# A change to a kernel

A Trainium2 kernel in Tile. Each change is traced through the code before it is run; then its result is given, and at the end why.

## The inputs

From the reference program:

~~~python
D_MODEL = 1024
BATCH = 1
SEQ = 512
DEPTH = 1
DILATED_GROUPS = ((128, 1), (512, 4), (2048, 16))
N_ATT_GROUPS = 3
ATT_HEADS_PER_GROUP = 4
ATT_HEAD_DIM = 128
ATT_WIDTH = N_ATT_GROUPS * ATT_HEADS_PER_GROUP * ATT_HEAD_DIM
ATT_OUT_WIDTH = ATT_HEADS_PER_GROUP * ATT_HEAD_DIM
ATT_Q_BLOCK = 128
ROPE_THETA = 500000.0
ROPE_DIMS = ATT_HEAD_DIM // 4
MLSTM_HEADS = 4
MLSTM_WIDTH = D_MODEL
MLSTM_HEAD_DIM = MLSTM_WIDTH // MLSTM_HEADS
MLSTM_CHUNK = 64
CONV_WIDTH = 4
D_FF = ((8 * D_MODEL // 3 + 127) // 128) * 128
RMS_EPS = 1e-6
COL_SIZES = (ATT_WIDTH, ATT_WIDTH, ATT_WIDTH, 2 * MLSTM_WIDTH, MLSTM_WIDTH, MLSTM_WIDTH,
             MLSTM_HEADS, MLSTM_HEADS, D_MODEL, D_MODEL)
IN_WIDTH = 3 * ATT_WIDTH + 4 * MLSTM_WIDTH + 2 * MLSTM_HEADS + 2 * D_MODEL
DEPTH_2 = 2
N_MIXERS = 2
N_HEADS = 16
HEAD_DIM = 64
N_KV_HEADS = 4
GROUP = N_HEADS // N_KV_HEADS
IDX_HEADS = 8
IDX_DIM = 64
TOPK_MAX = 256
Q_BLOCK = 128
ROPE_THETA_2 = 10000.0
CONV_WIDTH_2 = 3
def setup_inputs(seed=0):
    out = dict(first_inputs(seed))
    for name, value in second_inputs(seed + 1).items():
        if name != "x":
            out[name + "_2"] = value
    return out
def setup_inputs(seed=0):
    import zlib
    import numpy as np
    out = dict(_drawn_inputs(seed))
    spreads = {}
    factors = {'conv_b': 8.0,
     'mlstm_i_bias': 64.0,
     'ffn2_post_g': 3.201,
     'norm1_g_2': 6.359,
     'norm2_g_2': 8.0,
     'attn_q_norm_g_2': 8.0,
     'attn_k_norm_g_2': 8.0,
     'idx_k_ln_g_2': 8.0,
     'idx_k_ln_b_2': 8.0}
    for name, (base, spread) in spreads.items():
        noise = np.random.default_rng([zlib.crc32(name.encode()), seed]).standard_normal(out[name].shape)
        drawn = base * np.exp(spread * noise) if base else spread * noise
        out[name] = __import__('jax').numpy.asarray(drawn.astype(out[name].dtype))
    for name, factor in factors.items():
        out[name] = (out[name] * factor).astype(out[name].dtype)
    return out
~~~

## The kernel

This version passes the check below. Parts that the changes do not touch are left out, as marked.

~~~python
import math
from contextlib import ExitStack
import numpy as np
import concourse.bass as bass
import concourse.tile as tile
from concourse import mybir
from concourse._compat import with_exitstack
F32 = mybir.dt.float32
F32R = mybir.dt.float32r
BF = mybir.dt.bfloat16
I32 = mybir.dt.int32
AF = mybir.ActivationFunctionType
ALU = mybir.AluOpType
AX = mybir.AxisListType
P = 128
S = 512
D = 1024
ND = D // P
NT = S // P
DFF = 2816
EPS = 1e-6
NEG = -1e30
STAGES = ("ffn1", "mix", "ffn2", "dsa", "ffn3", "conv", "ffn4")
MIX_COLS = {}
# ... lines 25 to 29 left out
DSA_COLS = {"q": 0, "k": 1024, "v": 1280, "qi": 1536, "ki": 2048, "wi": 2112}
C_ID, C_INV, C_PERM, C_ZSEL, C_EXP, C_MASK, C_ROPC, C_ROPS, C_END = (
    0, 128, 130, 258, 458, 714, 1866, 2378, 2890)
C_KEEP = C_PERM
# ... lines 34 to 60 left out
class Weights:
    NRAW, NHL = 3, 4
    def __init__(self, nc, raw_pool, hl_pool, aside_pools, plan):
        self.nc, self.rp, self.hp, self.ap = nc, raw_pool, hl_pool, aside_pools
        self.units = []
        self.chunks = []
        for key, src, kt, cols, subs, aside in plan:
            self.chunks.append((src, kt, cols, len(self.units) + len(subs)))
            for s in subs:
                self.units.append((key, len(self.chunks) - 1, s, aside))
        self.raw = {}
        self.parts = {}
        self.n_load = self.n_split = self.n_take = self.n_done = self.n_ring = 0
        self.pool_lo = False
    def _load(self):
        src, kt, cols, _ = self.chunks[self.n_load]
        t = self.rp.tile([P, kt, cols], F32, tag="raw", name=f"raw{self.n_load}")
        self.nc.sync.dma_start(t, src)
        self.raw[self.n_load] = t
        self.n_load += 1
    def _loads(self):
        whole = 0
        if self.n_split < len(self.units):
            whole = self.units[self.n_split][1]
        else:
            whole = len(self.chunks)
        while self.n_load < min(len(self.chunks), whole + self.NRAW):
            self._load()
    def pump(self, most=None):
        nc = self.nc
        todo = len(self.units) if most is None else most
        while self.n_split < min(len(self.units), self.n_done + 2 * self.NHL) and todo:
# ... lines 93 to 100 left out
            hi, lo = (p.tile(shape, F32R, tag=t, name=f"{t}{self.n_split}") for p, t in pools)
# ... lines 102 to 108 left out
    def take(self, key):
        if self.n_split <= self.n_take:
            self.pump()
        assert self.units[self.n_take][0] == key, (self.units[self.n_take][0], key)
        got = self.parts.pop(self.n_take)
        self.n_take += 1
        return got
    def done(self):
        self.n_ring -= not self.units[self.n_done][3]
        self.n_done += 1
        self.pump()
def chunk_T(key, w, k0, kt, c0, cols, aside=False):
    src = w[k0 * P:(k0 + kt) * P, c0:c0 + cols].rearrange("(k p) c -> p k c", p=P)
    subs = [(0, kt, c, min(c + P, cols)) for c in range(0, cols, P)]
    return (key, src, kt, cols, subs, aside)
def chunk_N(key, w, k0, kt, c0, cols):
    src = w[k0 * P:(k0 + kt) * P, c0:c0 + cols].rearrange("(k p) c -> p k c", p=P)
    subs = [(k, k + 2, 0, cols) for k in range(0, kt, 2)]
    return (key, src, kt, cols, subs, False)
HALVES = ((0, 12), (12, 10))
def plan_out(key, w):
    plan = [chunk_T(key, w, 0, ND, c, 256) for c in range(0, D - 256, 256)]
    plan.append(chunk_T(key, w, 0, ND, D - 256, P))
    return plan + [chunk_T(key, w, k, ND // 2, D - P, P, True) for k in (0, ND // 2)]
def plan_ffn(n, wg, wu, wd, aside=True):
    plan = []
    for t0, nt in HALVES:
# ... lines 136 to 146 left out
def plan_mix(A):
    w = A["w_in"][0]
    C = MIX_COLS
# ... lines 150 to 156 left out
    def qk(n):
        return [chunk_T("mix", w, 0, ND, C["qk"] + o + 256 * n, 256) for o in (0, 1024)]
# ... lines 159 to 171 left out
def plan_dsa(A):
    w = A["attn_w_in_2"][0]
    C = DSA_COLS
    plan = [chunk_T("dsa", w, 0, ND, C["ki"], 72)]
    plan += [chunk_T("dsa", w, 0, ND, C["qi"] + 256 * c, 256) for c in range(2)]
    plan.append(chunk_T("dsa", w, 0, ND, C["k"], 256))
    plan += [chunk_T("dsa", w, 0, ND, C["q"] + 256 * c, 256) for c in range(4)]
    plan.append(chunk_T("dsa", w, 0, ND, C["v"], 256))
    return plan + plan_out("dsa", A["attn_w_out_2"][0])
def plan_conv(A):
    w = A["conv_w_in_2"][0]
    plan = []
    for d in range(0, ND, 2):
        for n in (1, 2, 0):
            plan.append(chunk_T("conv", w, 0, ND, D * n + P * d, 256))
    return plan + plan_out("conv", A["conv_w_out_2"][0])
@with_exitstack
def body(ctx: ExitStack, tc: tile.TileContext, A: dict, consts: bass.AP, out: bass.AP,
# ... lines 190 to 193 left out
    cp = ctx.enter_context(tc.tile_pool(name="cst", bufs=1))
    bp = ctx.enter_context(tc.tile_pool(name="big", bufs=1))
    rawp = ctx.enter_context(tc.tile_pool(name="raw", bufs=Weights.NRAW))
    hlp = ctx.enter_context(tc.tile_pool(name="hl", bufs=Weights.NHL))
    tp = ctx.enter_context(tc.tile_pool(name="tmp", bufs=4))
    sp = ctx.enter_context(tc.tile_pool(name="side", bufs=2))
    sp1 = ctx.enter_context(tc.tile_pool(name="side1", bufs=2))
    cl = ctx.enter_context(tc.tile_pool(name="col", bufs=8))
    pmm = ctx.enter_context(tc.tile_pool(name="pmm", bufs=4, space=bass.MemoryType.PSUM))
    pbg = ctx.enter_context(tc.tile_pool(name="pbg", bufs=1, space=bass.MemoryType.PSUM))
    uniq = [0]
    def nm(s):
        uniq[0] += 1
        return f"{s}_{uniq[0]}"
    def big(tag, dt=F32, shape=(P, S)):
        return bp.tile(list(shape), dt, tag=tag, name=nm(tag))
    def tmp(shape=(P, S), dt=F32):
        return tp.tile(list(shape), dt, tag="t", name=nm("t"))
    def side(tag, shape, dt=F32):
        return sp.tile(list(shape), dt, tag=tag, name=nm(tag))
    def colt(shape=(P, 4)):
        return cl.tile(list(shape), F32, tag="col", name=nm("col"))
    def pm():
        return pmm.tile([P, S], F32, tag="mm", name=nm("mm"))
    def pb(tag):
        return pbg.tile([P, 1024], F32, tag=tag, name=nm(tag))
# ... lines 220 to 225 left out
        elif st in ("ffn3", "ffn4"):
# ... lines 227 to 234 left out
    W = Weights(nc, rawp, hlp, (((sp, "ada_w"), (sp, "ada_w")), ((sp1, "wide"), (sp1, "wide"))), plan)
    xn = {}
    for j in range(NT):
        for h in range(2):
            xn[j, h] = big(f"U{2 * j + h}")
            nc.sync.dma_start(xn[j, h], A["x"][0, P * j:P * (j + 1), S * h:S * (h + 1)])
    cst = cp.tile([P, C_KEEP], F32, tag="cst", name="cst")
    nc.scalar.dma_start(cst, consts[:, 0:C_KEEP])
    ident = cst[:, C_ID:C_ID + P]
    masks = cp.tile([P, 1152], BF, tag="masks", name="masks")
    nc.gpsimd.dma_start(masks, consts[:, C_MASK:C_MASK + 1152])
    dram = ctx.enter_context(tc.tile_pool(name="dram", bufs=1, space=bass.MemoryType.DRAM))
    inv_col, sgn_col = cst[:, C_INV:C_INV + 1], cst[:, C_INV + 1:C_INV + 2]
    W.pump()
    ones = cp.tile([P, P], F32, tag="ones", name="ones")
    nc.vector.memset(ones, 1.0)
    mhalf = cp.tile([P, 4], F32, tag="mhalf", name="mhalf")
    nc.vector.memset(mhalf, -0.5)
# ... lines 253 to 255 left out
    for n in ("ffn1_pre_g", "ffn1_post_g", "mix_pre_g", "mix_post_g", "ffn2_pre_g", "ffn2_post_g",
              "mlstm_head_g", "conv_b", "norm1_g_2", "norm2_g_2", "conv_w_2"):
        a = A[n]
        if n == "conv_w_2":
            a = a[0]
        r = a.shape[0] * a.shape[1] // P
        nc.scalar.dma_start(rowsA[at:at + r, :], a.rearrange("l (r p) -> (l r) p", p=P))
        colA[n] = at
# ... lines 264 to 268 left out
    nc.scalar.dma_start(rowsB[64:72, :], A["c_2"].rearrange("l (r p) -> (l r) p", p=P))
    for i, n in enumerate(("attn_q_norm_g_2", "attn_k_norm_g_2", "idx_k_ln_g_2", "idx_k_ln_b_2")):
        for h in range(2):
            nc.scalar.dma_start(rowsB[72 + i:73 + i, 64 * h:64 * h + 64], A[n])
    gb = cp.tile([P, 1], F32, tag="gb", name="gb")
    nc.vector.memset(gb, 0.0)
    nc.scalar.dma_start(gb[0:4, :], A["mlstm_i_bias"].rearrange("o h -> h o"))
    nc.scalar.dma_start(gb[32:36, :], A["mlstm_f_bias"].rearrange("o h -> h o"))
    cA = cp.tile([P, P], F32, tag="cA", name="cA")
    cB = cp.tile([P, P], F32, tag="cB", name="cB")
    for rows, cols in ((rowsA, cA), (rowsB, cB)):
        ps = pm()
        nc.tensor.transpose(ps[:, :P], rows, ident)
        nc.vector.tensor_copy(cols, ps[:, :P])
    def gcol(n, d, n_cols=1):
        c = colA[n] + d
        return cA[:, c:c + n_cols]
    half_post = {}
    for n in ("ffn1_post_g", "ffn2_post_g"):
        half_post[n] = cp.tile([P, ND], F32, tag="h" + n, name="h" + n)
        nc.vector.tensor_scalar(half_post[n], gcol(n, 0, ND), 0.5, None, op0=ALU.mult)
    X = [big(f"X{d}") for d in range(ND)]
    table = [None]
    def act(o, i, f, **kw):
        want = "nle" if f in (AF.Exp, AF.Ln) else "silu" if f == AF.Silu else "sig" if f == AF.Sigmoid else "sin" if f == AF.Sin else None
        if want is not None and want != table[0]:
            if want == "nle":
                nc.scalar.preload_act_table_set("natural_log_exp_and_others")
            table[0] = want
        nc.scalar.activation(o, i, f, **kw)
    csilu = cp.tile([P, ND], F32, tag="csilu", name="csilu")
    act(csilu, cB[:, 64:72], AF.Silu)
    class Sums:
        def __init__(self):
            self.acc = self.r = None
            self.n = [0, 0]
            self.rest = {}
            self.work = {}
        def square(self, t, h=None):
            c = cols_of(h)
            if self.n[h or 0] == 0:
                self.acc = self.acc or side("acc", (P, S))
                sq = self.acc
            else:
                sq = side("sq", (P, S))
            nc.scalar.activation(sq[:, c], t[:, c], AF.Square)
            for i in (0, 1) if h is None else (h,):
                self.n[i] += 1
            return sq
        def add(self, t, final, eng=None, h=None, sq=None):
            c = cols_of(h)
            sq = sq or self.square(t, h)
            if final:
                self.rest[h] = sq
            elif sq is not self.acc:
                (eng or nc.vector).tensor_tensor(self.acc[:, c], self.acc[:, c], sq[:, c], op=ALU.add)
        def gather(self, h=None):
            ps = pb("B" if h else "A")
            blocks = range(NT) if h is None else range(2 * h, 2 * h + 2)
            rest = {j: self.rest.get(j // 2, self.rest.get(None)) for j in blocks}
            todo = [(j, self.acc, rest[j] is None) for j in blocks]
            todo += [(j, rest[j], True) for j in blocks if rest[j] is not None]
            for i, (j, t, stop) in enumerate(todo):
                nc.tensor.matmul(ps[:, P * j:P * (j + 1)], t[:, P * j:P * (j + 1)], ones, start=i == 0,
                                 stop=stop, skip_group_check=True)
            v, y = colt(), colt()
            c = slice(blocks[0], blocks[-1] + 1)
            nc.vector.tensor_scalar(v[:, c], ps[:, P * blocks[0]:P * blocks[-1] + 1:P], 1.0 / D, EPS,
                                    op0=ALU.mult, op1=ALU.add)
            nc.gpsimd.tensor_tensor(y[:, c], v[:, c], mhalf[:, c], op=ALU.pow)
            self.work[h] = ps, blocks, c, v, y
        def root(self, h=None):
            _, _, c, v, y = self.work[h]
            z = colt()
            self.r = self.r or colt()
            nc.vector.tensor_tensor(z[:, c], y[:, c], y[:, c], op=ALU.mult)
            nc.vector.scalar_tensor_tensor(z[:, c], v[:, c], -0.5, z[:, c], op0=ALU.mult, op1=ALU.mult)
            nc.vector.scalar_tensor_tensor(self.r[:, c], z[:, c], 1.5, y[:, c], op0=ALU.add, op1=ALU.mult)
        def spread(self, h=None):
            ps, blocks = self.work[h][:2]
            for j in blocks:
                nc.tensor.matmul(ps[:, S + P * j:S + P * (j + 1)], self.r[:, j:j + 1].to_broadcast([P, P]),
                                 ident, start=True, stop=True)
            return ps[:, S:2 * S]
    def cols_of(h):
        return slice(0, S) if h is None else slice(256 * h, 256 * h + 256)
    def mm3(ps, whi, wlo, hhi, hlo, start, stop):
        nc.tensor.matmul(ps, whi, hhi, start=start, stop=False)
        nc.tensor.matmul(ps, whi, hlo, start=False, stop=False)
        nc.tensor.matmul(ps, wlo, hhi, start=False, stop=stop)
    side_work = []
    slow_work = []
    deferred = []
    def step():
        todo, deferred[:] = deferred[:], []
        for f in todo:
            f()
        if side_work:
            try:
                next(side_work[0])
            except StopIteration:
                side_work.pop(0)
    def slow_step():
        if slow_work:
            try:
                next(slow_work[0])
            except StopIteration:
                slow_work.pop(0)
    def finish_side():
        while side_work or deferred:
            step()
    def one_T(key, rhs, m=P):
        hi, lo = W.take(key)
        ps = pm()
        n = len(rhs)
        for k in range(n):
            mm3(ps[:m], hi[:, k, :], lo[:, k, :], rhs[k][0], rhs[k][1], k == 0, k == n - 1)
        return ps
    beside = []
    def proj_T(key, n, rhs, evac, group=0, m=P, late=None, got=None, end=None):
        K = len(rhs)
        if group:
            parts = [W.take(key) for _ in range(group)]
            pss = [pm() for _ in range(group)]
            def products(c, ks, h):
                (hi, lo), ps, t = parts[c], pss[c], cols_of(h)
                for k in ks:
                    mm3(ps[:hi.shape[2], t], hi[:, k, :], lo[:, k, :], rhs[k][0][:, t], rhs[k][1][:, t],
                        k == 0, k == K - 1)
# ... lines 398 to 412 left out
            for c, ps in enumerate(pss):
                products(c, range(cut, K), 1)
                if late and c == 0:
                    late.root()
                    W.done()
                    continue
                step()
                if late and c == 1:
                    got(late.spread())
                    evac(0, pss[0])
                evac(c, ps)
                while late and len(deferred) > 1:
                    deferred.pop(0)()
                W.done()
        for c in range(group, n):
            if end and c == n - 1:
                two = [W.take(key), W.take(key)]
                def products(ps, ks, h):
                    t = cols_of(h)
                    for k in ks:
                        (hi, lo), kk = two[k // (K // 2)], k % (K // 2)
                        mm3(ps[:, t], hi[:, kk, :], lo[:, kk, :], rhs[k][0][:, t], rhs[k][1][:, t], k == 0, k == K - 1)
                last_in_halves(products, K, lambda ps, h: evac(c, ps, h), end)
                W.done()
                W.done()
# ... lines 438 to 442 left out
            slow_step()
    def last_in_halves(products, K, evac, sums):
        p0, p1 = pm(), pm()
        products(p0, range(K), 0)
        evac(p0, 0)
        products(p1, range(K // 2), 1)
        sums().gather(0)
        products(p1, range(K // 2, K), 1)
        sums().root(0)
        evac(p1, 1)
    def in_halves(sums, make, between=None):
        todo = between or [lambda: sums.gather(1), lambda: sums.root(1)]
        Rs = big("R")
        for _ in half_maker(sums, make, 0, Rs):
            if todo:
                todo.pop(0)()
        beside.append(lambda: [None for _ in half_maker(sums, make, 1, Rs)])
    def half_maker(sums, make, h, Rs):
        R = sums.spread(h)
        t = cols_of(h)
        nc.scalar.copy(Rs[:, t], R[:, t])
        made = [make(d, h, R, Rs) for d in range(ND)]
        next(made[0])
        for d in range(ND):
            if d + 1 < ND:
                next(made[d + 1])
            next(made[d])
            if d:
                next(made[d - 1], None)
            if d == ND - 1:
                next(made[d], None)
            yield
    def proj_N(key, kt, lhs, evac, mids=()):
        pss = [pm() for _ in range(NT)]
        for k0 in range(0, kt, 2):
            hi, lo = W.take(key)
# ... lines 479 to 481 left out
            for k, j in order:
                ahi, alo = lhs(k, j)
                s, e = k == 0, k == kt - 1
                nc.tensor.matmul(pss[j], ahi, hi[:, k - k0, :], start=s, stop=False)
                nc.tensor.matmul(pss[j], ahi, lo[:, k - k0, :], start=False, stop=False)
                nc.tensor.matmul(pss[j], alo, hi[:, k - k0, :], start=False, stop=e)
                if e and j < len(mids) and mids[j]:
                    mids[j]()
            step()
# ... lines 491 to 495 left out
    def split(hi, lo, src):
        nc.scalar.copy(hi, src)
        nc.vector.tensor_tensor(lo, src, hi.bitcast(F32), op=ALU.subtract)
    def h_tiles():
        return [(big(f"H{d}", F32R), big(f"L{d}", F32R)) for d in range(ND)]
    xs = [None]
    def x_square(d, h=None):
        if d == 0 and not h:
            xs[0] = Sums()
        return xs[0].square(X[d], h)
    def x_done(d, h=None, soon=True, sq=None):
        sq = sq or x_square(d, h)
        xs[0].add(X[d], d == ND - 1 and (soon or h == 1), nc.gpsimd if d < 5 or h is not None else nc.vector, h, sq)
    def gain_only(n):
        H = h_tiles()
        def make(d, h=None):
            hi, lo = H[d]
            g, t = gcol(n, d), cols_of(h)
            nc.scalar.activation(hi[:, t], X[d][:, t], AF.Copy, scale=g)
            return lambda: nc.vector.scalar_tensor_tensor(lo[:, t], X[d][:, t], g, hi.bitcast(F32)[:, t],
                                                          op0=ALU.mult, op1=ALU.subtract)
        return H, make
    def to_sbuf(ps, tag):
        t = big(tag)
        nc.scalar.copy(t, ps)
        return t
    left_over = []
    def times_norm(out, a, d, t, R, Rs):
        if d % 2:
            nc.gpsimd.tensor_tensor(out, a, Rs[:, t], op=ALU.mult)
        else:
            nc.vector.tensor_tensor(out, a, R[:, t], op=ALU.mult)
    def normed(gains, shift):
        H = h_tiles()
        def make(d, h, R, Rs):
            t = cols_of(h)
            hi, lo = H[d]
            xr = tmp()[:, t]
            times_norm(xr, X[d][:, t], d, t, R, Rs)
            yield
            nc.vector.tensor_scalar(xr, xr, gains(d), shift(d), op0=ALU.mult, op1=ALU.add)
            nc.scalar.copy(hi[:, t], xr)
            yield
            nc.vector.tensor_tensor(lo[:, t], xr, hi.bitcast(F32)[:, t], op=ALU.subtract)
        in_halves(xs[0], make, left_over)
        return H
    def ffn(key, H, late, down, end, closing=None):
        R = None
        def got(ps):
            nonlocal R
            R = to_sbuf(ps, "R")
        for half, (t0, nt) in enumerate(HALVES):
            acts = [(big(f"U{2 * i}", F32R), big(f"U{2 * i + 1}", F32R)) for i in range(nt)]
            sil = {}
            def evac(c, ps):
                q, up, i = c // 4, (c % 4) // 2, c % 2
                if not up:
                    s = tmp()
                    if late is not None:
                        nc.vector.tensor_tensor(s, ps, R, op=ALU.mult)
                        act(s, s, AF.Silu)
                    else:
                        act(s, ps, AF.Silu)
                    sil[2 * q + i] = s
                else:
                    s = sil.pop(2 * q + i)
                    nc.vector.tensor_tensor(s, s, ps, op=ALU.mult)
                    if late is not None:
                        nc.gpsimd.tensor_tensor(s, s, R, op=ALU.mult)
                    split(*acts[2 * q + i], s)
            proj_T(key, 2 * nt, H, evac, group=0 if half else 4, late=None if half else late, got=got)
            kh = nt // 2
            def products(ps, parts, ks, h=None):
                t = cols_of(h)
                for k in ks:
                    (hi, lo), kk = parts[k // kh], k % kh
                    mm3(ps[:, t], hi[:, kk, :], lo[:, kk, :], acts[k][0][:, t], acts[k][1][:, t], k == 0, k == nt - 1)
            for dp in range(0, ND - 2, 2):
                pss = [pm(), pm()]
                for part in range(2):
                    for i in range(2):
                        got = {part: W.take(key)}
                        if part and leaving:
                            give(leaving.pop(0))
                        products(pss[i], got, range(part * kh, part * kh + kh))
# ... lines 581 to 584 left out
            for d in (ND - 2, ND - 1):
                if half and end and d == ND - 1:
                    for _ in closing or ():
                        pass
                    got = [W.take(key), W.take(key)]
                    last_in_halves(lambda ps, ks, h: products(ps, got, ks, h), nt,
                                   lambda ps, h: down(half, d, ps, h), end)
                    W.done()
                    W.done()
                    break
                ps = pm()
                for part in range(2):
                    got = {part: W.take(key)}
                    if part and leaving:
                        give(leaving.pop(0))
                    products(ps, got, range(part * kh, part * kh + kh))
# ... lines 601 to 603 left out
                    slow_step()
                    if half and closing:
                        next(closing, None)
    def post_norm(F, sums, gains, more=None):
        def make(d, h, R, Rs):
            t = cols_of(h)
            times_norm(F[d][:, t], F[d][:, t], d, t, R, Rs)
            yield
            nc.vector.scalar_tensor_tensor(X[d][:, t], F[d][:, t], gains(d), X[d][:, t], op0=ALU.mult, op1=ALU.add)
            lo = more(d, h) if more else None
            square = x_square(d, h)
            yield
            if lo:
                lo()
            x_done(d, h, not more, square)
        if more:
            in_halves(sums, make)
            return
        Rs = big("U23")
        first = half_maker(sums, make, 0, Rs)
        next(first)
        sums.gather(1)
        next(first)
        sums.root(1)
        for _ in first:
            pass
        second = half_maker(sums, make, 1, Rs)
        next(second)
        next(second)
        xs[0].gather(0)
        next(second)
        xs[0].root(0)
        next(second)
        def go_on():
            next(second)
        left_over.extend([go_on] * 3 + [lambda: (next(second), next(second, None), xs[0].gather(1)),
                                        lambda: None, lambda: xs[0].root(1)])
    def ffn_block1(n, H, following):
        F = [None] * ND
        sums = Sums()
        def down(half, d, ps, h=None):
            t = cols_of(h)
            if half == 0:
                F[d] = big(f"F{d}")
                nc.scalar.copy(F[d], ps)
            else:
                nc.vector.tensor_tensor(F[d][:, t], F[d][:, t], ps[:, t], op=ALU.add)
                sums.add(F[d], d == ND - 1, nc.gpsimd if d < 5 else nc.vector, h)
        def closing():
            while slow_work:
                slow_step()
                yield
            if not following and "dsa" in stages:
                yield from modulation_end()
        ffn(n, H, xs[0], down, lambda: sums, closing())
        H, make = gain_only(following) if following else (None, None)
        hp = half_post[f"{n}_post_g"]
        post_norm(F, sums, lambda d: hp[:, d:d + 1], make)
        return H
    arow = cp.tile([P, P], F32, tag="arow", name="arow")
    modc = cp.tile([P, 96], F32, tag="modc", name="modc")
    gsc = cp.tile([P, 4, ND], F32, tag="gsc", name="gsc")
    def modulation(layers=(0, 1)):
        todo = [(layer, cg, k) for layer in layers for cg in range(8) for k in range(ND)]
        loaded = {}
        def load(i):
            if i < len(todo):
                layer, cg, k = todo[i]
                loaded[i] = side("ada_w", (P, 768))
                nc.gpsimd.dma_start(loaded[i], A["ada_w_2"][layer, k * P:(k + 1) * P, 768 * cg:768 * (cg + 1)])
        waiting = []
        def reduce(layer, cg, acc):
            ps = pb("A")
            nc.tensor.matmul(ps[0:1, 0:512], ones[:, 0:1], acc[:, 0:512], start=True, stop=True)
            nc.tensor.matmul(ps[0:1, 512:768], ones[:, 0:1], acc[:, 512:768], start=True, stop=True)
            for h in range(2):
                row = side("sq", (P, S))
                nc.scalar.copy(row[0:1, 0:384], ps[0:1, 384 * h:384 * (h + 1)])
                r0 = 48 * layer + 6 * cg + 3 * h
                nc.sync.dma_start(arow[r0:r0 + 3, :], row[0:1, 0:384])
        load(0)
        for i, (layer, cg, k) in enumerate(todo):
            load(i + 1)
            w = loaded.pop(i)
            if k == 0:
                acc = sp1.tile([P, 768], F32, tag="wide", name=nm("wide"))
                nc.vector.tensor_scalar(acc, w, csilu[:, 0:1], None, op0=ALU.mult)
            else:
                nc.vector.scalar_tensor_tensor(acc, w, csilu[:, k:k + 1], acc, op0=ALU.mult, op1=ALU.add)
            if k == 3 and waiting:
                reduce(*waiting.pop())
            if k == ND - 1:
                waiting.append((layer, cg, acc))
            yield
        while waiting:
            reduce(*waiting.pop())
    def modulation_end():
        br = tmp((96, P))
        nc.sync.dma_start(br, A["ada_b_2"].rearrange("l (r p) -> (l r) p", p=P))
        nc.vector.tensor_tensor(br, arow[0:96], br, op=ALU.add)
        yield
        ps = pm()
        nc.tensor.transpose(ps[:, 0:96], br, ident[0:96, 0:96])
        nc.vector.tensor_copy(modc, ps[:, 0:96])
        for layer in range(2):
            for i, n in enumerate(("norm1_g_2", "norm2_g_2")):
                sc = modc[:, 48 * layer + 24 * i + 8:48 * layer + 24 * i + 16]
                nc.vector.scalar_tensor_tensor(gsc[:, 2 * layer + i, :], sc, 1.0,
                                               gcol(n, ND * layer, ND), op0=ALU.add, op1=ALU.mult)
    def mod(layer, what, d):
        c = 48 * layer + 8 * what + d
        return modc[:, c:c + 1]
    def ada_norm(layer, i):
        return normed(lambda d: gsc[:, 2 * layer + i, d:d + 1], lambda d: mod(layer, 3 * i, d))
    def gated(layer, i):
        def add(d, ps, h=None):
            t = cols_of(h)
            nc.vector.scalar_tensor_tensor(X[d][:, t], ps[:, t], mod(layer, 3 * i + 2, d), X[d][:, t],
                                           op0=ALU.mult, op1=ALU.add)
        return add
    final_stage = stages[-1]
    leaving = []
    def give(d):
        ps = pb("B")
        for j in range(NT):
            nc.tensor.transpose(ps[:, P * j:P * (j + 1)], X[d][:, P * j:P * (j + 1)], ident)
        o = tmp((P, NT, P))
        nc.scalar.copy(o, ps[:, 0:S])
        nc.sync.dma_start(out[0, :, P * d:P * (d + 1)].rearrange("(j p) c -> p j c", p=P), o)
    def ffn_block2(key, layer, is_last):
        H = ada_norm(layer, 1)
        add = gated(layer, 1)
        def down(half, d, ps, h=None):
            add(d, ps, h)
            if half:
                if is_last:
                    leaving.append(d)
                else:
                    x_done(d, h)
        ffn(key, H, None, down, None if is_last else lambda: xs[0])
        while leaving:
            give(leaving.pop(0))
    def conv_block(layer):
        H = ada_norm(layer, 0)
        add = gated(layer, 0)
        Z = [(big(f"U{2 * i}", F32R), big(f"U{2 * i + 1}", F32R)) for i in range(ND)]
        hold = {}
        def evac(c, ps):
            dp, what, i = c // 6, (c % 6) // 2, c % 2
            d = 2 * dp + i
            if what == 0:
                hold[i] = tmp()
                nc.scalar.copy(hold[i], ps)
            elif what == 1:
                t = hold[i]
                nc.vector.tensor_tensor(t, t, ps, op=ALU.mult)
                y = tmp()
                c0 = colA["conv_w_2"]
                w = [cA[:, c0 + ND * j + d:c0 + ND * j + d + 1] for j in range(3)]
                nc.scalar.activation(y, t, AF.Copy, scale=w[2])
                nc.vector.scalar_tensor_tensor(y[:, 1:], t[:, :S - 1], w[1], y[:, 1:], op0=ALU.mult, op1=ALU.add)
                nc.vector.scalar_tensor_tensor(y[:, 2:], t[:, :S - 2], w[0], y[:, 2:], op0=ALU.mult, op1=ALU.add)
                hold[i] = y
            else:
                y = hold.pop(i)
                nc.vector.tensor_tensor(y, y, ps, op=ALU.mult)
                split(*Z[d], y)
        proj_T("conv", 24, H, evac, group=4)
        def evac_out(d, ps, h=None):
            add(d, ps, h)
            x_done(d, h)
        proj_T("conv", ND, Z, evac_out, end=lambda: xs[0])
    def rstd_wide(out, v, t, scale, bias):
        act(t, v, AF.Ln, scale=scale, bias=bias)
        act(out, t, AF.Exp, scale=-0.5)
    def mixer(H, following):
        xsum = xs[0]
        keep = dram.tile([ND, P, S], F32, name="keep_x")
# ... lines 782 to 784 left out
        acol = cp.tile([P, NT, 4], F32, tag="acol", name="acol")
        gates_out = {}
        def gate_rows():
# ... lines 788 to 810 left out
            M = t2[0:4]
# ... lines 812 to 824 left out
        R = None
        rcol = cp.tile([P, 2, 4], F32, tag="rcol", name="rcol")
        def norms(ps):
            nonlocal R
            R = to_sbuf(ps, "R")
            for d in range(ND):
                nc.sync.dma_start(keep[d], X[d])
            nc.vector.tensor_copy(rcol[:, 0], xsum.r)
            ps = pb("B")
            for r in range(4):
                nc.tensor.transpose(ps[:, P * r:P * (r + 1)], R[:, r:S:4], ident)
            nc.vector.tensor_copy(rcol[:, 1], ps[:, 0:S:P])
# ... lines 837 to 839 left out
        QK = {}
        def att_heads(hh):
# ... lines 842 to 861 left out
            def transposed(pr):
                ps = pb("B")
                for b in range(6):
                    nc.tensor.transpose(ps[:, P * b:P * (b + 1)], pr[:, P * b:P * (b + 1)], ident)
                pt = sp1.tile([P, 768], F32, tag="wide", name=nm("wide"))
                nc.scalar.copy(pt, ps[:, 0:768])
                return ps[:, 768:896], pt
            def values(r, ps, pt):
                vs = [va[0, x] for x in range(4)] + [va[1, r], va[2, r]]
                for b, v in enumerate(vs):
                    nc.tensor.matmul(ps, v[:, vc], pt[:, P * b:P * (b + 1)], start=(b == 0), stop=(b == 5))
                hi, lo = att[hh]
                nc.scalar.copy(hi[:, r:S:4], ps)
                nc.vector.tensor_tensor(lo[:, r:S:4], ps, hi.bitcast(F32)[:, r:S:4], op=ALU.subtract)
# ... lines 876 to 908 left out
            def evac(c, ps, hh=hh):
                t = QK[hh][c]
                nc.vector.tensor_tensor(t.rearrange("p (r n) -> p n r", r=4), ps.rearrange("p (n r) -> p n r", r=4),
                                        R.rearrange("p (n r) -> p n r", r=4), op=ALU.mult)
                x1 = t[0:32]
                t1, t2 = tmp(), side("sq", (P, S))
                nc.vector.stream_shuffle(t2[0:32], x1, [(i + 16) % 32 for i in range(32)])
                nc.gpsimd.tensor_tensor(t1[0:32], x1, ropc[0:32], op=ALU.mult)
                nc.gpsimd.tensor_tensor(t2[0:32], t2[0:32], rops[0:32], op=ALU.mult)
                deferred.append(lambda: nc.vector.tensor_tensor(x1, t1[0:32], t2[0:32], op=ALU.add))
# ... lines 919 to 926 left out
        def evac_ga(d, ps):
            part[d] = big(f"X{d}")
            nc.vector.tensor_tensor(part[d], ps, R, op=ALU.mult)
        proj_T("mix", ND, H, evac_ga)
        def att_gates():
            for d in range(ND):
                act(part[d], part[d], AF.Sigmoid)
                if d % 4 == 3:
                    yield
        side_work.append(att_gates())
        qk = {}
        def qk_tile(n, i, is_k):
            o = 4 * n + i + 2 * is_k
            return big(f"U{o}" if o < 12 else f"U{o + 8}")
        def evac_qk(n):
            def evac(c, ps):
                is_k, i = c // 2, c % 2
                t = 8 * is_k + 2 * n + i
                x, y = tmp(), qk_tile(n, i, is_k)
                w = [cB[:, 16 * j + t:16 * j + t + 1] for j in range(4)]
                b = gcol("conv_b", t)
                nc.vector.tensor_tensor(x, ps, R, op=ALU.mult)
                nc.scalar.activation(y, x, AF.Identity, scale=w[3], bias=b)
                for sh in (1, 2, 3):
                    nc.vector.scalar_tensor_tensor(y[:, sh:], x[:, :S - sh], w[3 - sh], y[:, sh:],
                                                   op0=ALU.mult, op1=ALU.add)
                qk[n, is_k, i] = y
# ... lines 954 to 982 left out
            def score(ps, o, j):
                for i in range(2):
                    nc.tensor.matmul(ps[:, o:o + S - P * j], k[i][:, P * j:P * (j + 1)], q[i][:, P * j:],
                                     start=(i == 0), stop=(i == 1))
            def weigh(t, ps):
                nc.vector.scalar_tensor_tensor(t, ps, 1.0 / 16.0, t, op0=ALU.mult, op1=ALU.mult)
# ... lines 989 to 1046 left out
        def sig(c, ps):
            s = gated_by[c] = tmp()
            nc.vector.tensor_tensor(s, ps, R, op=ALU.mult)
            act(s, s, AF.Sigmoid)
        proj_T("mix", ND, att, lambda d, ps: nc.vector.tensor_tensor(part[d], part[d], ps, op=ALU.mult))
        ML = [None] * ND
# ... lines 1053 to 1061 left out
            def tag(j, is_k):
                o = 4 * n + j + 2 * is_k
                return f"U{o}" if o < 12 else f"U{o + 8}"
# ... lines 1065 to 1072 left out
            def evac_ml(c, ps):
                d = dp + c
                s = gated_by.pop(c)
                nc.vector.tensor_tensor(s, s, ps, op=ALU.mult)
                e = nc.vector if d >= ND - 2 else nc.gpsimd
                e.tensor_tensor(part[d], part[d], s, op=ALU.add)
            def merge(some):
                for d in some:
                    merged[d] = (big(f"H{d}", F32R), big(f"L{d}", F32R))
                    split(*merged[d], part[d])
                    X[d] = big(f"X{d}")
                    nc.sync.dma_start(X[d], keep[d])
# ... lines 1085 to 1088 left out
        F = [None] * ND
        sums = Sums()
        def evac_out(d, ps, h=None):
            t = cols_of(h)
            if not h:
                F[d] = big(f"F{d}")
            nc.scalar.copy(F[d][:, t], ps[:, t])
            sums.add(F[d], d == ND - 1, nc.gpsimd if d < 5 else nc.vector, h)
        proj_T("mix", ND, merged, evac_out, group=4, end=lambda: sums)
        H, make = gain_only(following) if following else (None, None)
# ... lines 1099 to 1110 left out
        for _ in range(6):
# ... lines 1112 to 1117 left out
        for o, turn, add in ((cos, 0.25, math.pi / 2), (sin, 0.0, 0.0)):
# ... lines 1119 to 1132 left out
    def newton(y, v, scale, t):
        nc.vector.tensor_tensor(t, y, y, op=ALU.mult)
        nc.vector.scalar_tensor_tensor(t, v, -0.5 * scale, t, op0=ALU.mult, op1=ALU.mult)
        nc.vector.scalar_tensor_tensor(y, t, 1.5, y, op0=ALU.add, op1=ALU.mult)
    def dsa_block(layer):
        some = sp1.tile([P, 768], F32, tag="wide", name="dsa_consts")
        nc.scalar.dma_start(some[:, 0:C_MASK - C_ZSEL], consts[:, C_ZSEL:C_MASK])
        H = ada_norm(layer, 0)
        cos, sin = trig["cos"], trig["sin"]
        wscale = 8.0 ** -0.5 * 64.0 ** -0.5
        def rope(raw, n=P, then=None):
            t = tmp()[0:n]
            for a in range(0, n, 64):
                nc.sync.dma_start(t[a:a + 32], raw[a + 32:a + 64])
                nc.sync.dma_start(t[a + 32:a + 64], raw[a:a + 32])
            nc.gpsimd.tensor_tensor(raw, raw, cos[0:n], op=ALU.mult)
            def rest():
                nc.gpsimd.tensor_tensor(t, t, sin[0:n], op=ALU.mult)
                nc.vector.tensor_tensor(raw, raw, t, op=ALU.add)
                if then:
                    deferred.append(then)
            deferred.append(rest)
        QI = [big(f"U{i}") for i in range(4)]
        kiA, kiB = big("U4"), big("U5")
        KZ = [(big(f"U{6 + 2 * g}"), big(f"U{7 + 2 * g}")) for g in range(4)]
# ... lines 1158 to 1160 left out
        def evac_qi(c, ps):
            nc.scalar.copy(QI[c], ps)
            rope(QI[c])
        ready = []
        wcol = cp.tile([P, P], F32, tag="arow", name="wcol")[:, 0:8 * NT].rearrange("p (j h) -> p j h", h=8)
        def evac_ki(c, ps):
# ... lines 1167 to 1169 left out
            def rest():
# ... lines 1171 to 1179 left out
                nc.scalar.activation(v, x, AF.Square)
                def more():
                    p2 = pb("A")[:, 0:S]
                    nc.tensor.matmul(p2[0:64], ones[0:64, 0:64], v, start=True, stop=True)
                    nc.vector.tensor_scalar(v, p2[0:64], 1.0 / 64, EPS, op0=ALU.mult, op1=ALU.add)
                    act(y, v, AF.Ln)
                    act(y, y, AF.Exp, scale=-0.5)
                    newton(y, v, 1.0, side("acc", (P, S))[0:64])
                    nc.vector.tensor_tensor(x, x, y, op=ALU.mult)
                    nc.vector.tensor_scalar(x, x, cB[0:64, 74:75], cB[0:64, 75:76], op0=ALU.mult, op1=ALU.add)
                    def last():
                        nc.scalar.copy(kiA[0:64], x)
                        nc.scalar.copy(kiB[64:128], x)
                        ready.append(True)
                    rope(x, 64, last)
# ... lines 1195 to 1201 left out
        TAKEN = -3e38
# ... lines 1203 to 1251 left out
        def squares(t, ps, start, stop):
            sq = side("acc", (P, S))
            nc.scalar.activation(sq, ps, AF.Square)
            def add():
                nc.tensor.matmul(ss[0:20, 0:S] if t >= 2 else ss[0:20, S:2 * S], zsel[:, t, :], sq,
                                 start=start, stop=stop)
            deferred.append(lambda: deferred.append(add))
        kraw = [big("F5"), big("F0")]
        def evac_k(c, ps):
# ... lines 1261 to 1264 left out
            def rest():
                v, y = tmp()[0:4], sp1.tile([P, 768], F32, tag="wide", name=nm("wide"))[0:4, 0:S]
# ... lines 1267 to 1269 left out
                newton(y, v, 1.0, tmp()[0:4])
                def more():
                    for t in range(2):
                        p1 = pm()
                        nc.tensor.matmul(p1, kexp[t], y, start=True, stop=True)
                        o = kraw[t]
                        nc.vector.tensor_tensor(o, o, p1, op=ALU.mult)
                        def last(t=t, o=o):
                            for i, (a, b) in ((0, KZ[2 * t]), (1, KZ[2 * t + 1])):
                                nc.scalar.copy(a[0:64], o[64 * i:64 * i + 64])
                                nc.scalar.copy(b[64:128], o[64 * i:64 * i + 64])
                        rope(o, then=last)
# ... lines 1282 to 1286 left out
        Q = [big(f"U{14 + i}") for i in range(8)]
        def evac_q(c, ps):
            nc.scalar.activation(Q[c], ps, AF.Copy, scale=cB[:, 72:73])
            squares(2 + c, ps, c == 0, c == 7)
            rope(Q[c])
        V = [big("F6"), big("F7")]
        def evac_v(c, ps):
            raw = tmp()
            nc.scalar.copy(raw, ps)
            def rest():
                pt = pm()
                for j in range(NT):
                    nc.tensor.transpose(pt[:, P * j:P * (j + 1)], raw[:, P * j:P * (j + 1)], ident)
                for jj in range(2):
                    nc.scalar.copy(V[jj].rearrange("p (j c) -> p j c", j=2)[:, :, P * c:P * (c + 1)],
                                   pt[:, 256 * jj:256 * (jj + 1)].rearrange("p (j c) -> p j c", j=2))
            deferred.append(rest)
# ... lines 1304 to 1307 left out
        ps = pm()
# ... lines 1309 to 1316 left out
        O = [(big(f"H{i}", F32R), big(f"L{i}", F32R)) for i in range(8)]
# ... lines 1318 to 1339 left out
        def transposed(u):
            j, hp = units[u]
            n = P * (j + 1)
            ps = pb("AB"[u % 2])
            trans[u] = []
            for i, pr in enumerate(probs.pop(u)):
                for b in range(j + 1):
                    nc.tensor.transpose(ps[:, S * i + P * b:S * i + P * (b + 1)], pr[:, P * b:P * (b + 1)], ident)
            for i in range(2):
                pt = side("ada_w", (P, 768)) if i else sp1.tile([P, 768], F32, tag="wide", name=nm("wide"))
                nc.scalar.copy(pt[:, 0:n], ps[:, S * i:S * i + n])
                trans[u].append(pt)
# ... lines 1352 to 1376 left out
        add = gated(layer, 0)
        def evac_out(d, ps, h=None):
            add(d, ps, h)
            x_done(d, h)
        proj_T("dsa", ND, O, evac_out, group=4, end=lambda: xs[0])
    pre = {"ffn1": "ffn1_pre_g", "mix": "mix_pre_g", "ffn2": "ffn2_pre_g"}
    H, make = gain_only(pre[stages[0]]) if stages[0] in pre else (None, None)
    for d in range(ND):
        ps = pm()
# ... lines 1386 to 1393 left out
        for _ in modulation(mod_layers):
# ... lines 1395 to 1398 left out
    for n, st in enumerate(stages):
        following = pre.get(stages[n + 1]) if n + 1 < len(stages) else None
        if st in ("ffn1", "ffn2"):
# ... lines 1402 to 1405 left out
            H = ffn_block1(st, H, following)
        elif st == "mix":
            H = mixer(H, following)
# ... lines 1409 to 1431 left out
_INS = ['x', 'ffn1_pre_g', 'ffn1_w_gate', 'ffn1_w_up', 'ffn1_w_down', 'ffn1_post_g', 'mix_pre_g',
# ... lines 1433 to 1438 left out
def build(inputs, first=0, last=len(STAGES)):
    import concourse.bacc as bacc
    nc = bacc.Bacc("TRN2", target_bir_lowering=False, num_devices=1)
    arrays, A = {}, {}
    for name in _INS:
        a = np.ascontiguousarray(inputs[name])
        arrays[f"in_{name}_dram"] = a
        A[name] = nc.dram_tensor(f"in_{name}_dram", a.shape, mybir.dt.from_np(a.dtype), kind="ExternalInput").ap()
    arrays["consts_dram"] = shape_constants()
    consts = nc.dram_tensor("consts_dram", arrays["consts_dram"].shape, F32, kind="ExternalInput").ap()
    out = nc.dram_tensor("out_0_dram", (1, S, D), F32, kind="ExternalOutput").ap()
# ... lines 1450 to 1452 left out
def kernel(**inputs):
    from concourse.bass_utils import run_bass_kernel_spmd
    nc, arrays = build(inputs)
    r = run_bass_kernel_spmd(nc, [arrays], core_ids=[0])
    return r.results[0]["out_0_dram"]
~~~

## The check

Each version is built for the chip and then run in the instruction-level simulator with its race detector on. The run must end, and the outputs must be finite and agree with the reference within bounds. A version can fail by a data race, a semaphore race, a deadlock, NaN or inf, wrong values, a read of memory that it has not written, or a refusal by the build. The simulator fills memory that was never written with NaN and refuses most reads of bytes that still belong to an earlier tile. Tile gives a tile its slot at its first write; tiles of one tag take their slots in the order in which the code first writes them, while other ready work may be reordered; a deadlock over slots is found when the kernel is built.

## Change 1, to the kernel above

~~~diff
--- before.py
+++ after.py
@@ -275,11 +275,11 @@
     nc.scalar.dma_start(gb[0:4, :], A["mlstm_i_bias"].rearrange("o h -> h o"))
     nc.scalar.dma_start(gb[32:36, :], A["mlstm_f_bias"].rearrange("o h -> h o"))
     cA = cp.tile([P, P], F32, tag="cA", name="cA")
-    cB = cp.tile([P, P], F32, tag="cB", name="cB")
+    cB = cp.tile([P, 76], F32, tag="cB", name="cB")
     for rows, cols in ((rowsA, cA), (rowsB, cB)):
         ps = pm()
         nc.tensor.transpose(ps[:, :P], rows, ident)
-        nc.vector.tensor_copy(cols, ps[:, :P])
+        nc.vector.tensor_copy(cols, ps[:, :cols.shape[1]])
     def gcol(n, d, n_cols=1):
         c = colA[n] + d
         return cA[:, c:c + n_cols]
@@ -299,8 +299,9 @@
     csilu = cp.tile([P, ND], F32, tag="csilu", name="csilu")
     act(csilu, cB[:, 64:72], AF.Silu)
     class Sums:
-        def __init__(self):
+        def __init__(self, idle=False):
             self.acc = self.r = None
+            self.idle = pb("A") if idle else None
             self.n = [0, 0]
             self.rest = {}
             self.work = {}
@@ -318,19 +319,26 @@
         def add(self, t, final, eng=None, h=None, sq=None):
             c = cols_of(h)
             sq = sq or self.square(t, h)
-            if final:
+            if self.idle and h == 0:
+                self.to_columns(self.idle, [(j, sq, final) for j in (0, 1)], self.n[0] == 1)
+            elif final:
                 self.rest[h] = sq
             elif sq is not self.acc:
                 (eng or nc.vector).tensor_tensor(self.acc[:, c], self.acc[:, c], sq[:, c], op=ALU.add)
+        def to_columns(self, ps, todo, start=True):
+            for i, (j, t, stop) in enumerate(todo):
+                nc.tensor.matmul(ps[:, P * j:P * (j + 1)], t[:, P * j:P * (j + 1)], ones, start=start and i == 0,
+                                 stop=stop, skip_group_check=True)
         def gather(self, h=None):
-            ps = pb("B" if h else "A")
             blocks = range(NT) if h is None else range(2 * h, 2 * h + 2)
             rest = {j: self.rest.get(j // 2, self.rest.get(None)) for j in blocks}
             todo = [(j, self.acc, rest[j] is None) for j in blocks]
             todo += [(j, rest[j], True) for j in blocks if rest[j] is not None]
-            for i, (j, t, stop) in enumerate(todo):
-                nc.tensor.matmul(ps[:, P * j:P * (j + 1)], t[:, P * j:P * (j + 1)], ones, start=i == 0,
-                                 stop=stop, skip_group_check=True)
+            if self.idle and h == 0:
+                ps = self.idle
+            else:
+                ps = pb("B" if h else "A")
+                self.to_columns(ps, todo)
             v, y = colt(), colt()
             c = slice(blocks[0], blocks[-1] + 1)
             nc.vector.tensor_scalar(v[:, c], ps[:, P * blocks[0]:P * blocks[-1] + 1:P], 1.0 / D, EPS,
@@ -451,12 +459,19 @@
         sums().root(0)
         evac(p1, 1)
     def in_halves(sums, make, between=None):
-        todo = between or [lambda: sums.gather(1), lambda: sums.root(1)]
+        todo = [lambda: sums.gather(1), lambda: sums.root(1)]
         Rs = big("R")
+        def second():
+            for _ in half_maker(sums, make, 1, Rs):
+                pass
+        if between:
+            beside.extend([lambda: None] * 3 + todo + [second])
+            todo = between
+        else:
+            beside.append(second)
         for _ in half_maker(sums, make, 0, Rs):
             if todo:
                 todo.pop(0)()
-        beside.append(lambda: [None for _ in half_maker(sums, make, 1, Rs)])
     def half_maker(sums, make, h, Rs):
         R = sums.spread(h)
         t = cols_of(h)
@@ -499,9 +514,9 @@
     def h_tiles():
         return [(big(f"H{d}", F32R), big(f"L{d}", F32R)) for d in range(ND)]
     xs = [None]
-    def x_square(d, h=None):
+    def x_square(d, h=None, idle=False):
         if d == 0 and not h:
-            xs[0] = Sums()
+            xs[0] = Sums(idle)
         return xs[0].square(X[d], h)
     def x_done(d, h=None, soon=True, sq=None):
         sq = sq or x_square(d, h)
@@ -611,7 +626,7 @@
             yield
             nc.vector.scalar_tensor_tensor(X[d][:, t], F[d][:, t], gains(d), X[d][:, t], op0=ALU.mult, op1=ALU.add)
             lo = more(d, h) if more else None
-            square = x_square(d, h)
+            square = x_square(d, h, not more)
             yield
             if lo:
                 lo()
@@ -636,8 +651,7 @@
         next(second)
         def go_on():
             next(second)
-        left_over.extend([go_on] * 3 + [lambda: (next(second), next(second, None), xs[0].gather(1)),
-                                        lambda: None, lambda: xs[0].root(1)])
+        left_over.extend([go_on] * 3 + [lambda: (next(second), next(second, None))])
     def ffn_block1(n, H, following):
         F = [None] * ND
         sums = Sums()
@@ -661,6 +675,7 @@
         post_norm(F, sums, lambda d: hp[:, d:d + 1], make)
         return H
     arow = cp.tile([P, P], F32, tag="arow", name="arow")
+    brow = []
     modc = cp.tile([P, 96], F32, tag="modc", name="modc")
     gsc = cp.tile([P, 4, ND], F32, tag="gsc", name="gsc")
     def modulation(layers=(0, 1)):
@@ -690,17 +705,20 @@
                 nc.vector.tensor_scalar(acc, w, csilu[:, 0:1], None, op0=ALU.mult)
             else:
                 nc.vector.scalar_tensor_tensor(acc, w, csilu[:, k:k + 1], acc, op0=ALU.mult, op1=ALU.add)
+            if (layer, cg, k) == (1, 6, 0):
+                brow.append(big("U22", F32, (96, P)))
+                nc.gpsimd.dma_start(brow[0], A["ada_b_2"].rearrange("l (r p) -> (l r) p", p=P))
             if k == 3 and waiting:
                 reduce(*waiting.pop())
             if k == ND - 1:
                 waiting.append((layer, cg, acc))
             yield
+        yield
         while waiting:
             reduce(*waiting.pop())
     def modulation_end():
         br = tmp((96, P))
-        nc.sync.dma_start(br, A["ada_b_2"].rearrange("l (r p) -> (l r) p", p=P))
-        nc.vector.tensor_tensor(br, arow[0:96], br, op=ALU.add)
+        nc.vector.tensor_tensor(br, arow[0:96], brow[0], op=ALU.add)
         yield
         ps = pm()
         nc.tensor.transpose(ps[:, 0:96], br, ident[0:96, 0:96])
~~~

### Trace

1. The diff in order.
- `cB` shrinks from [P,128] to [P,76], and its copy from PSUM is trimmed to match.
- `Sums` gains `idle`, a `pb("A")` tile (tag A, one slot, two PSUM banks).
- `add` sends half-0 squares straight to the PE through `to_columns`, with start given by `self.n[0] == 1`. `gather(0)` then skips its own matmuls.
- `in_halves` moves gather(1), root(1) and the second half into `beside` when `between` is given.
- `x_square` and `post_norm` pass `idle = not more`.
- `left_over` loses gather(1) and root(1).
- `brow` puts the `ada_b_2` rows in tag U22, shape (96,128), by gpsimd DMA at (1, 6, 0). `modulation` gains a yield, and `modulation_end` reads `brow[0]`.

2. `cB`: is any column at or past 76 read? The printed reads are `cB[:, 64:72]`, `72:73`, `74:75`, `75:76`, and `16 * j + t` with j at most 3 and t at most 15, so 63 at most. The last row filled in `rowsB` is `72 + i` with i = 3, that is 75. `cols.shape[1]` is 128 for `cA` and 76 for `cB`. This closes on the printed reads.

3. Slot of tag A. `sums.gather(0)` on the F sums leaves its tile in A, and `spread(0)` fills columns 512 to 767. `half_maker` reads that spread as R in `times_norm` for even d on VectorE, last at d = 6. The idle tile is a new tile of the same tag, first written by a matmul at `add` for d = 0. Can this lock?
- That matmul waits for the release after `times_norm` of d = 6.
- Squares of d = 1 and d = 2 take the two "sq" slots, and the square of d = 3 waits for the matmul of d = 1.
- `times_norm` of d = 4 and d = 6 needs only F[d] and R. The update of X[d] needs no "sq" tile. In half 0 no GpSimd add waits on a square any more.
- `sums.gather(1)` stands in the code before the first idle matmul and uses tag B.

The chain ends at work that is ready, so no cycle appears.

4. Operands of the new matmuls: `t[:, P * j:P * (j + 1)]` is fp32 in SBUF, `ones` is [P,P] fp32, and the output is 128 columns of the first bank of A. Half 0 has j = 0 and 1, so columns 0 to 255. For d = 0, `sq` is `self.acc`, whose columns 0 to 255 hold only square 0, because half 0 no longer adds into it. Squares 1 to 7 come as separate tiles. Each square is meant to be summed once, which is sound if the group starts correctly.

5. The start flag. The line is `self.to_columns(self.idle, [(j, sq, final) for j in (0, 1)], self.n[0] == 1)`, and `n[0]` is raised by `square`. What is `n[0]` when `add` runs for d = 0? In `make` of `post_norm`, `square = x_square(d, h, not more)` comes before a `yield`, and `x_done` comes after it. `half_maker` by hand:
- Before the loop: `next(made[0])` runs times_norm 0.
- d = 0: `next(made[1])` runs times_norm 1. `next(made[0])` runs the X update and square 0, so n[0] = 1. `if d` is false, so no `x_done`.
- d = 1: `next(made[2])` runs times_norm 2. `next(made[1])` runs square 1, so n[0] = 2. Only then does `next(made[0], None)` run `x_done(0)`, and `add` compares 2 == 1: False.
- d = 4: square 4 makes n[0] = 5, then `x_done(3)` compares 5 == 1: False.
- d = 7: square 7 makes n[0] = 8. `x_done(6)` and then `x_done(7)` both compare 8 == 1: False.

`x_done` does not square again, since `sq` is passed. No idle matmul ever carries start=True.

6. What does a group with no start do here? The Trainium skill's PSUM page says that a matmul without the first flag adds where the written bit is set and overwrites where it is clear, and that the bits belong to the physical bank. The last matmuls in the first bank of A are those of the F sums' `gather(0)`: start at i = 0 clears the bank, then blocks 0 and 1 set bits on columns 0 to 255. `spread(0)` writes with start=True at `ps[:, S + P * j:...]`, which lies in the second bank, so it clears nothing in the first. VectorE reads do not alter bits. When the idle matmuls arrive, columns 0 to 255 have their bits set and hold the row sums of F squared. The new sums are added on top.

7. Effect: `gather(0)` forms `v` from that bank times 1/1024 plus EPS, so for tokens 0 to 255 it holds mean(F²) + mean(X²) instead of mean(X²). `root(0)` and `spread(0)` scale the first half of the DSA input by too small a factor. Tokens 256 to 511 use `gather(1)` in tag B, whose `to_columns(ps, todo)` has the default start=True, so they are right. The error is finite, since the stale content is a written sum of squares and not unwritten memory.

8. `left_over` and `beside`. `left_over` now holds four entries, popped within the eight trips of `half_maker`, so the last half-1 `x_done` precedes `xs[0].gather(1)` in `beside`. Later stages find `left_over` empty, which is falsy, so gather(1) and root(1) run inside the loop, with one `second` in `beside`. The consumer of `beside` lies in left-out lines of `proj_T`. Whether it takes one entry per point or all of them cannot be told.

9. `brow` in U22. In `ffn`, half 0 has nt = 12 and takes U0 to U23; half 1 has nt = 10 and takes U0 to U19. If (1, 6, 0), step 112 of 128, falls in half 1 of ffn2, U22 is free. If it came before half 0's tiles, `modulation_end` would hold the slot while those tiles wait. The schedule of slow steps is in left-out lines, so this stays undecided. The gpsimd DMA writes all 96 rows before the add reads them, ordered by Tile. The extra `yield` only delays the last `reduce`, and `closing` drains `slow_work` before `modulation_end`.

10. Weighing. The missing start of step 5 happens on every schedule and depends on Python order alone. Steps 8 and 9 are only open. An accumulate onto a former tile's bytes might be refused by the simulator as a stale read, but the written bits make it a plain add, so the likeliest first sign is finite, wrong output for the first half of the sequence.

Verdict before the run: it gives wrong values (chance of passing: 6 in 100).

### Result

The version read memory that it had not written, or went out of bounds.

~~~text
RuntimeError: Attempt to read data for psum tensor A_1146_10909 (id: 322) accessed memory that's potentially conflicting with
  - A_1139_10870 (line 219, id: 321)
~~~

## Trying a fix

Step 5 found it. `A_1146` is the idle tile and `A_1139` the F sums' `gather(0)` tile, both made at line 219 by `pb`; the unstarted accumulate reads the older sums. A repair must start with square 0, the one held in `self.acc`, however late `add` runs.

~~~diff
--- before.py
+++ after.py
@@ -321,5 +321,5 @@
             sq = sq or self.square(t, h)
             if self.idle and h == 0:
-                self.to_columns(self.idle, [(j, sq, final) for j in (0, 1)], self.n[0] == 1)
+                self.to_columns(self.idle, [(j, sq, final) for j in (0, 1)], sq is self.acc)
             elif final:
                 self.rest[h] = sq
~~~

In half 0 only square 0 is `self.acc`, so start is set once, at block 0 of d = 0. It clears the bank's bits; block 1 overwrites and squares 1 to 7 accumulate. No tile or wait is added, and the slots, U22 included, already passed the build. The open risk is the consumer of `beside` in left-out lines: if half 1 is made after products that read it, a second fault appears. The patch will likely pass. Chance of passing: 87 in 100.

The patched version passed the check.

The pass confirms that the start test was the fault and that the left-out consumer of `beside`, named as a risk in the forecast, breaks nothing the check tests; the patched version was not run on a chip. The patch cures the fault and gives up no part of the change: half-0 squares still go to the PE as they come. It adds no order of its own. No second place needs it, since `gather` calls `to_columns(ps, todo)` with the default start.

## Why change 1 failed

The rule that decides the case is the check's: most reads of bytes that still belong to an earlier tile are refused, and a matmul without start reads its output where the written bits are set. Before the change `gather` issued the whole group in one loop with `start=i == 0`, so the first matmul cleared the bits whatever the tile before had left. A chip would be harmed: by the Trainium skill's PSUM page it would add onto the old sums with no error (not run).

The trace in hindsight. Steps 5 and 6 reached the cause, and their counts hold. Step 10 went wrong: "the written bits make it a plain add, so the likeliest first sign is finite, wrong output". It assumed that an add whose bits are set is no read of another tile's bytes. The stated check refuses such a read, and step 3 had itself called the idle tile "a new tile of the same tag". Together these put the refusal before any output comparison. Step 7's wrong scale factor describes what a chip would compute, not what the simulator reached. The open questions of steps 8 and 9 hid no failure: the patched version keeps the `beside` and `brow` lines and passed.

To carry over. When accumulation into a fresh PSUM tile is spread over generator trips, check the start test at the moment the matmul is issued, not when the square is made. If no start comes and the written bits of an earlier tile are still set there, forecast the refusal of that tile's bytes before wrong values.
